# A change to a kernel

A Trainium2 kernel in raw Bass. Each change is traced through the code before it is run; then its result is given, and at the end why.

## The inputs

From the reference program:

~~~python
D_MODEL = 1024
BATCH = 1
SEQ = 512
DEPTH = 2
EPS = 1e-6
HEAD_DIM = 64
Q_BLOCK = 128
LRU_WIDTH = 512
LRU_BLOCKS = 8
LRU_BLOCK = LRU_WIDTH // LRU_BLOCKS
CONV_WIDTH = 4
LRU_C = 8.0
NSA_HEADS = 8
NSA_KV_GROUPS = 2
NSA_HPG = NSA_HEADS // NSA_KV_GROUPS
CMP_LEN = 32
CMP_STRIDE = 16
CMP_HIDDEN = 128
SLC_LEN = 64
SLC_TOPN = 8
WIN = 512
FORCE_SCORE = 1e4
DSA_HEADS = 16
DSA_KV_HEADS = 2
DSA_HPG = DSA_HEADS // DSA_KV_HEADS
IDX_HEADS = 8
IDX_DIM = 64
IDX_TOPK_MAX = 256
D_FF = -(-8 * D_MODEL // (3 * 256)) * 256
NSA_Q = NSA_HEADS * HEAD_DIM
NSA_KV = NSA_KV_GROUPS * HEAD_DIM
IN0_SIZES = (LRU_WIDTH, LRU_WIDTH, NSA_Q, NSA_KV, NSA_KV, NSA_KV, NSA_KV, NSA_KV, NSA_KV, NSA_HEADS * 3)
IN0 = sum(IN0_SIZES)
MIX0 = LRU_WIDTH + NSA_Q
IN1_SIZES = (DSA_HEADS * HEAD_DIM, DSA_KV_HEADS * HEAD_DIM, DSA_KV_HEADS * HEAD_DIM, IDX_HEADS * IDX_DIM, IDX_DIM, IDX_HEADS)
IN1 = sum(IN1_SIZES)
MIX1 = DSA_HEADS * HEAD_DIM
A_WIDTH = D_MODEL // 2
CHUNK = 128
BLOCK = 128
def setup_inputs(seed=0):
    out = dict(first_inputs(seed))
    for name, value in second_inputs(seed + 1).items():
        if name != "x":
            out[name + "_2"] = value
    return out
def setup_inputs(seed=0):
    import zlib
    import numpy as np
    out = dict(_drawn_inputs(seed))
    spreads = {}
    factors = {'l0_norm_mix': 3.32,
     'l0_norm_ffn': 2.95,
     'l0_mod_b': 2.993,
     'l0_conv_b': 4.936,
     'l0_lru_ba': 8.0,
     'l0_lru_bx': 8.0,
     'l0_cmp_pe_k': 7.447,
     'l0_cmp_w1_k': 2.783,
     'l0_cmp_w2_k': 2.684,
     'l1_norm_mix': 3.877,
     'l1_norm_ffn': 2.92,
     'l1_mod_b': 4.042,
     'even_norm_g_2': 3.423,
     'even_b_in_2': 3.221,
     'even_v_ln_g_2': 8.0,
     'even_v_ln_b_2': 8.0,
     'even_b_s_2': 6.364,
     'even_conv_b_2': 3.26,
     'even_conv_ln_g_2': 16.002,
     'even_conv_ln_b_2': 16.433,
     'odd_norm_g_2': 8.0,
     'ffn_norm_g_2': 3.054,
     'ffn_conv_b_2': 3.133,
     'final_norm_g_2': 8.092}
    for name, (base, spread) in spreads.items():
        noise = np.random.default_rng([zlib.crc32(name.encode()), seed]).standard_normal(out[name].shape)
        drawn = base * np.exp(spread * noise) if base else spread * noise
        out[name] = jnp.asarray(drawn.astype(out[name].dtype))
    for name, factor in factors.items():
        out[name] = (out[name] * factor).astype(out[name].dtype)
    return out
~~~

## The kernel

This version passes the check below. Parts that the changes do not touch are left out, as marked.

~~~python
from contextlib import ExitStack
import numpy as np
import concourse.bass as bass
from concourse import mybir
F32 = mybir.dt.float32
F32R = mybir.dt.float32r
ALU = mybir.AluOpType
ACT = mybir.ActivationFunctionType
AX_X = mybir.AxisListType.X
P = 128
D = 1024
T = 512
KB = D // P
QB = T // P
HD = 64
# ... lines 16 to 26 left out
IDX_HEADS = 8
TAPS_LRU, TAPS_CONV, TAPS_FFN = 4, 31, 3
RING = 4
LRU_C = 8.0
IDX_SCALE = HD ** -0.5
# ... lines 32 to 39 left out
P_KS, P_KW, P_VS, P_VW = range(P_AGATE + LC, P_AGATE + LC + 4)
P_OUT0 = P_VW + 1
P_FFN0 = P_OUT0 + KB
P_QI = P_FFN0 + FFN_PANELS
P_V1 = P_QI + 4
P_KI = P_V1 + 2
P_Q1 = P_KI + 1
P_K1 = P_Q1 + KB
P_OUT1 = P_K1 + 1
P_FFN1 = P_OUT1 + KB
P_AG = P_FFN1 + FFN_PANELS
P_V2 = P_AG + 8
P_U = P_V2 + 4
P_OUT2 = P_U + 4
P_TAP = P_AG + 4
TAPS_WITH = {P_TAP + _n: taps for _n, taps in enumerate((2, 2, 2, 2, 2, 4, 2, 4, 4, 2))}
POOL_TAPS = sum(TAPS_WITH.values())
PE_TAPS = 18
DONE_ORDER = (0, 3, 2, 1)
P_FFN2 = P_OUT2 + KB
P_Q3 = P_FFN2 + FFN_PANELS
P_K3 = P_Q3 + KB
P_V3 = P_K3 + KB
P_OUT3 = P_V3 + KB
P_FFN3 = P_OUT3 + KB
N_PANELS = P_FFN3 + FFN_PANELS
assert all(p % 2 == 0 for p in (P_VS, P_V1, P_V2, P_V3))
MOD = 6 * KB
BATCHES = KB // 2
MOD_FIRST = 4 * BATCHES
PAIRS = (2 * MOD - MOD_FIRST) // 2
MOD_UNTIL = P_FFN0 + 2 * (2 * 8 + KB)
def summed(m):
    return BATCHES + m + 1
def pairs_used(q):
    return BATCHES + (q - MOD_FIRST) // 2
PAIR_AT = {}
for _p in range(MOD_UNTIL):
    if _p % 2 or _p in (P_AGATE, P_OUT0, P_OUT0 + 2):
        PAIR_AT[_p] = len(PAIR_AT)
assert len(PAIR_AT) == PAIRS and P_FFN0 % 2 == 0
# ... lines 81 to 87 stand in the diff
AT_ATTENTION = MOD_FIRST + 2 * (PAIR_AT[P_OUT0 - 1] + 1)
COLS = {}
_at = 0
for _name, _n in [
    ("c", KB), ("g0mix", KB), ("g0ffn", KB), ("g1mix", KB), ("g1ffn", KB), ("modb", 2 * MOD),
    ("lconv", TAPS_LRU * LC), ("lconvb", LC), ("ba", LC), ("bx", LC), ("lam", LC),
    ("final1", KB), ("even", KB), ("bu", 4), ("bga", 4), ("bgg", 4), ("cconv", TAPS_CONV * 4), ("cconvb", 4),
    ("clng", 4), ("clnb", 4), ("odd", KB), ("ffn2", KB), ("ffn3", KB),
    ("fw2", TAPS_FFN * 2 * FC), ("fb2", 2 * FC), ("fw3", TAPS_FFN * 2 * FC), ("fb3", 2 * FC), ("final2", KB),
]:
    COLS[_name] = _at
    _at += _n
N_COLS = _at
def build(nc, A):
    with ExitStack() as ctx:
        base = (nc.sbuf_base + 63) // 64 * 64
        place = [base]
        def sb(name, shape, dt=F32, at=None):
            size = int(np.prod(shape[1:])) * 4
            where = place[0] if at is None else at
            if at is None:
                place[0] += (size + 63) // 64 * 64
            return nc.alloc_sbuf_tensor_at(name, list(shape), dt, offset=where)
        def sem(name):
            return ctx.enter_context(nc.semaphore(name))
        bank = [ctx.enter_context(nc.psum_tensor(f"bank{n}", [P, 512], F32)) for n in range(8)]
        MODBANK = bank[7]
        FIRST_BANK = [bank[7], bank[4], bank[3], bank[7]]
        CHAIN = bank[6]
        x = sb("x", [P, KB, T])
        hx = place[0]
        h_hi = sb("h_hi", [P, KB, T], F32R)
        h_lo = sb("h_lo", [P, KB, T], F32R)
        raw = sb("raw", [P, RING, KB * P])
        mx = place[0] + 2 * RING * KB * P * 4
        w_hi = sb("w_hi", [P, RING, KB * P], F32R)
# ... lines 124 to 137 left out
        mask = sb("mask", [P, QB, T])
# ... lines 139 to 147 left out
        small = sb("small", [P, QB, 24])
# ... lines 149 to 202 left out
        iacc = v("iacc", [P, QB - 1, T], 0)
        irel = v("irel", [P, 4, T], 12)
# ... lines 205 to 274 left out
        pt_odd = sem("pt_odd")
        pv_done = sem("pv_done")
        factor_ready = sem("factor_ready")
        weights_ready = sem("weights_ready")
        ot_hi = sem("ot_hi")
        ot_lo = sem("ot_lo")
        spexp = sem("spexp")
        conv_ready = sem("conv_ready")
        lgate_done = sem("lgate_done")
        lsig_ready = sem("lsig_ready")
        ltanh_ready = sem("ltanh_ready")
        lsqrt_ready = sem("lsqrt_ready")
        ldecay_ready = sem("ldecay_ready")
        agelu_ready = sem("agelu_ready")
        y_ready = sem("y_ready")
        y_hi = sem("y_hi")
        y_lo = sem("y_lo")
        hid_done = sem("hid_done")
        blocks_ready = sem("blocks_ready")
        hid_ready = sem("hid_ready")
        cmp_done = sem("cmp_done")
        cmp_ready = sem("cmp_ready")
        gate_done = sem("gate_done")
        gate_split = sem("gate_split")
        gate_sig = sem("gate_sig")
        gate_turned = sem("gate_turned")
        hid_turned = sem("hid_turned")
        hid_copied = sem("hid_copied")
        cs_added = sem("cs_added")
        scanned = sem("scanned")
        cs_done = sem("cs_done")
        cmax_ready = sem("cmax_ready")
        cexp_ready = sem("cexp_ready")
        cpt_done = sem("cpt_done")
        cpt_copied = sem("cpt_copied")
        cscaled = sem("cscaled")
# ... lines 311 to 316 stand in the diff
        tap_added = sem("tap_added")
        gate_scaled = sem("gate_scaled")
        sg_ready = sem("sg_ready")
        bias_added = sem("bias_added")
        u_ready = sem("u_ready")
        v_gelu = sem("v_gelu")
        var_ready = sem("var_ready")
        vstd_ready = sem("vstd_ready")
        vln_ready = sem("vln_ready")
        mix_done = sem("mix_done")
        mean_done = sem("mean_done")
        centred = sem("centred")
        cn_ready = sem("cn_ready")
        diag_ready = sem("diag_ready")
        rb4_ready = sem("rb4_ready")
        pe_taps_done = sem("pe_taps_done")
        chunk3_ready = sem("chunk3_ready")
        conv_done = sem("conv_done")
        dev_squares = sem("dev_squares")
        rot_copied = sem("rot_copied")
        rot_done = sem("rot_done")
        def taps_beside(p):
            start = 1 + sum(n for q, n in TAPS_WITH.items() if q < p)
            return range(start, start + TAPS_WITH.get(p, 0))
        def diag(k):
            return diag16[:, k, :] if k < 16 else diag_rest[:, k - 16, :]
        TAP_BANK = (7, None, 6, 5)
        PE_TAP_BANK, MEAN_BANK = 4, 7
        DEV_BANK = (6, 5, 4, 7)
        block = ctx.enter_context(nc.Block())
        def col(name, n=0):
            at = COLS[name] + n
            return cols[:, at:at + 1]
        one, zero = plain[:, 0:1], plain[:, 1:2]
        H_OF = {0: 0, 1: 1, 2: 2, 3: 3, 5: 4, 7: 5, 8: 6, 9: 7}
        SQ_AT = [KB * (r - (r > 6)) for r in range(12)]
# ... lines 353 to 355 left out
        first, second = (h_hi, h_lo), (g_hi, g_lo)
# ... lines 357 to 365 left out
            return col({4: "final1", 7: "ffn2", 8: "odd", 9: "ffn3", 10: "final2"}[r], k)
        def shift(r, k):
            if r < 4:
                at = (r // 2) * MOD + (0 if r % 2 == 0 else 3 * KB) + k
                return modv[:, at:at + 1]
            return zero
        def out_gate(layer, ffn, n):
            if layer < 2:
                at = layer * MOD + (5 if ffn else 2) * KB + n
                return modv[:, at:at + 1]
            return one
        TURNS = ((QB - 1, 0), (QB - 2, 1))
        PAIRS0 = [(i, c, br) for both in TURNS for c in range(4) for br in (1, 2) for i in both]
        PAIRS1 = [(i, c, 0) for both in TURNS for c in range(KB) for i in both]
        N_PAIR = len(PAIRS1)
        assert len(PAIRS0) == N_PAIR
        def rows_of(b):
            return slice(HD * b, HD * b + HD)
        def q_of(run, pair, b):
            i, c, _ = pair
            return (q0, q1, q3)[run][rows_of(b), c, P * i:P * i + P]
        def k_of(run, pair, b):
            i, c, br = pair
            n = P * (i + 1)
            if run == 0:
                return (ksT, kwT)[br - 1][rows_of(b), 0:n]
            return k1[rows_of(b), 0:n] if run == 1 else k3[rows_of(b), c, 0:n]
        def place_of(pair, b):
            c = pair[1]
            return 2 * c + b
        def v_of(run, pair, b, j):
            _, c, br = pair
            if run == 0:
                return vtok0[:, j, P * (br - 1) + HD * b:P * (br - 1) + HD * b + HD]
            if run == 1:
                return v1t[:, j, HD * b:HD * b + HD]
# ... lines 402 to 407 stand in the diff
        FIRST_OUT = (4, 0, 0)
        def group_of(run, n):
            return n // GROUP[run]
        def group_ended(run, n):
            return n >= 0 and n % GROUP[run] == GROUP[run] - 1
        def blocks_of(run, n, of):
            i = PAIRS1[n][0]
            both = sorted(TURNS[0] if i in TURNS[0] else TURNS[1])
            assert both[0] == min(PAIRS0[n][0], PAIRS0[n ^ 1][0])
            return of[:, both[0]:both[1] + 1:both[1] - both[0], :]
        def place_in_group(run, n):
            i = (PAIRS0, PAIRS1, PAIRS1)[run][n][0]
            return P * (1 if i >= QB // 2 else 0)
        def group_bank(run, n):
            return bank[4 + group_of(run, n) % 2]
        def row_of(n, b, w):
            return prob[:, PROB_SLOT[n % PROB_STEPS], b, 0:w]
        def out_block(run, n, of):
            k = FIRST_OUT[run] + (PAIRS0, PAIRS1, PAIRS1)[run][n][1]
            return blocks_of(run, n, of[:, k, :].rearrange("p (i t) -> p i t", i=QB))
        def out_landed(run, k):
            return OT_AT[run] + GROUPS[run] // 2 + k - FIRST_OUT[run] + 1
        def odd_by_scalar(run, n):
            return run == 0 and n % 2 == 0 or run == 1 and n < N_PAIR // 2
        SCORE_BANKS = ((0, 1, 6), (0, 1, 6, 7), (0, 1, 6, 7))
        PROB_SLOT = (0, 2, 3, 1)
        def score_bank(run, n, b):
            own = SCORE_BANKS[run]
            return bank[4 + b] if n == 0 else bank[own[(2 * n + b - 2) % len(own)]]
        @block.sync
        def _(sp_):
            def load_raw(p, slot=None, after=None):
                if after is not None:
                    sp_.wait_ge(lo_ready, after)
                sp_.dma_start(raw[:, p % RING if slot is None else slot, :], A["panels"][p])\
                    .then_inc(raw_landed[p % RING if slot is None else slot], 16)
# ... lines 444 to 472 left out
            for p in range(p_first + 4 * n, N_PANELS):
                load_raw(p, after=p - RING + 1)
        @block.gpsimd
        def _(pool):
            def split_lo(p, slot):
                pool.wait_ge(hi_ready, p + 1)
                pool.tensor_tensor(w_lo[:, slot, :], raw[:, slot, :], w_hi[:, slot, :].bitcast(F32), ALU.subtract)\
                    .then_inc(lo_ready, 1)
            def split_from(p0, n):
                if n >= RING:
                    with pool.Fori(0, n // RING) as it:
                        for j in range(RING):
                            split_lo(it * RING + (p0 + j), (p0 + j) % RING)
                for p in range(p0 + n // RING * RING, p0 + n):
                    split_lo(p, p % RING)
            def weights(run, n):
                at = N_PAIR * run + n
                w, u = P * ((PAIRS0, PAIRS1, PAIRS1)[run][n][0] + 1), 2 * at % 64
                both = prob[:, PROB_SLOT[n % PROB_STEPS], :, 0:w]
                pool.wait_ge(factor_ready, at + 1)
                pool.tensor_tensor(both, both, stat[:, 2, u:u + 2].rearrange("p (b o) -> p b o", o=1)
                                   .broadcast_to((P, 2, w)), ALU.mult).then_inc(weights_ready, 1)
            def attention(run):
                for n in range(1 if run in EARLY else 0, N_PAIR):
                    weights(run, n)
                    if run == 0 and n in (8, 9, 10, 11):
                        recurrence_low(n - 8)
            def recurrence_low(c):
                pool.wait_ge(y_hi, c + 1)
                of = (2, 3, 0, 1)[c]
                pool.tensor_tensor(h_lo[:, of, :], ya[:, of, :], h_hi[:, of, :].bitcast(F32), ALU.subtract).then_inc(y_lo, 1)
            for n in range(KB // 2):
                pool.wait_ge(squares_ready, 2 * n + 2)
                pool.tensor_tensor(sq0[:, 2 * n, :], sq0[:, 2 * n, :], sq0[:, 2 * n + 1, :], ALU.add).then_inc(two_added, 1)
            split_from(0, P_OUT0 + 2)
# ... lines 508 to 514 stand in the diff
            pool.affine_select(out=wsT[:, :, :], in_=wsT[:, :, :], compare_op=ALU.is_ge, fill=0.0, base=0,
                               pattern=[[0, 8], [1, P]], channel_multiplier=-1).then_inc(ws_masked, 1)
            split_from(P_AG, P_TAP + RING - P_AG)
            for p in range(P_TAP + RING, P_OUT2 + RING):
                split_lo(p, p % RING)
                for k in taps_beside(p - RING):
                    pool.wait_ge(tap_made, k)
                    pool.tensor_tensor(cout[:, 1, :], cout[:, 1, :], tapped[:, k % 2, :], ALU.add).then_inc(tap_added, 1)
                    pool.drain()
            split_from(P_OUT2 + RING, P_OUT3 + 2 - P_OUT2 - RING)
            weights(2, 0)
            split_from(P_OUT3 + 2, 2)
            attention(2)
            split_from(P_OUT3 + RING, N_PANELS - P_OUT3 - RING)
        @block.tensor
        def _(pe):
            def three(out, w_h, w_l, m_h, m_l, start, stop):
                pe.matmul(out, w_h, m_h, start=start, stop=False)
                pe.matmul(out, w_h, m_l, start=False, stop=False)
                return pe.matmul(out, w_l, m_h, start=False, stop=stop)
            def first_batch(n):
                pe.wait_ge(first_landed[n], 16)
                if n == 3:
                    pe.wait_ge(first_added, 1)
                for k in range(KB):
                    pe.matmul(FIRST_BANK[n][:, 0:1], first_mods[n][:, 0, P * k:P * k + P], csil[:, k:k + 1],
                              start=(k == 0), stop=(k == KB - 1))
                pe.wait_ge(mod_summed, n + 1)
                for w in range(1, 4):
                    m = pe.matmul(FIRST_BANK[n][:, w:w + 1], modsum[:, w, :], ones[:, 0:1], start=True, stop=True)
                m.then_inc(mod_used, 1)
            def mod_pair(m, summed_value, column, slot):
                pe.wait_ge(mod_summed, summed_value)
                for w in range(2):
                    last = pe.matmul(column(w), modsum[:, slot + w, :], ones[:, 0:1], start=True, stop=True)
                last.then_inc(mod_used, 1)
# ... lines 551 to 565 left out
            def panel(p, slot, m_hi, m_lo, nk=KB, moving=None):
                pe.wait_ge(lo_ready, p + 1)
                if not isinstance(p, int) or p >= RING:
                    pe.wait_ge(bank_free, p - RING + 1)
                for k in range(nk):
                    if moving is not None:
                        pe.wait_ge(moving[0], moving[1] + k + 1)
                    wh, wl = w_hi[:, slot, P * k:P * k + P], w_lo[:, slot, P * k:P * k + P]
                    m = three(bank[slot][:, :], wh, wl, m_hi[:, k, :], m_lo[:, k, :], k == 0, k == nk - 1)
                m.then_inc(panel_done, 1)
# ... lines 576 to 587 left out
            def panels(p0, n, m_hi, m_lo, nk=KB, moving=None, mods=False):
                with pe.Fori(0, n // 4) as it:
                    for j in range(4):
                        panel(it * 4 + (p0 + j), (p0 + j) % RING, m_hi, m_lo, nk, moving if j == 0 else None)
                        if mods and j % 2:
                            m = PAIR_AT[p0 + j]
                            q = MOD_FIRST + 2 * m
                            mod_pair(m, it * 2 + summed(m), lambda w: mod_column(it * 4 + (q + w)), 2 * (m % 2))
                for p in range(p0 + n // 4 * 4, p0 + n):
                    panel(p, p % RING, m_hi, m_lo, nk)
                    if mods:
                        with_mods(p)
# ... lines 600 to 645 left out
            def ffn(layer, p0, r):
                f, p = FC * layer, p0
                up, down = UP_FROM[layer], DOWN_FROM[layer]
                for n, size in enumerate(PARTS):
                    begun = 0
                    if n == 0 and r in FOLDED:
                        panel(p, p % RING, *up, moving=(h_lo_ready, KB * H_OF[r]))
                        column_sums(r)
                        panel(p + 1, (p + 1) % RING, *up)
                        spread(r, bank[5], QB)
                        begun = 2
                    elif n == 0:
                        by_k(p, *up, KB * H_OF[r], range(KB))
                        panel(p + 3, (p + 3) % RING, *up)
# ... lines 660 to 662 left out
                    panels(p + begun, 2 * size - begun, *up, mods=p < MOD_UNTIL)
                    p += 2 * size
                    if layer == 1 and n == len(PARTS) - 1:
                        panels(p, KB, *down, size, moving=(f_lo_ready, f))
                    else:
                        two_first(p, *down, size, f)
                        panels(p + 2, KB - 2, *down, size, mods=p < MOD_UNTIL)
# ... lines 670 to 749 left out
            by_k(0, h_hi, h_lo, 0, (0, 1, 2, 3))
            first_batch(2)
            first_batch(3)
            by_k(0, h_hi, h_lo, 0, (4, 5, 6, 7))
# ... lines 754 to 770 left out
            def gate_products():
                pe.wait_ge(gate_split, 2)
                for k in range(KB):
                    m = three(bank[5][0:24, :], wg_hi[:, k, :], wg_lo[:, k, :], h_hi[:, k, :], h_lo[:, k, :],
# ... lines 775 to 803 left out
            for p in range(3, P_VS):
                panel(p, p % RING, h_hi, h_lo)
# ... lines 806 to 812 left out
                elif p == 5:
                    pe.wait_ge(lsig_ready, 2)
                    gate_products()
                elif p == 6:
                    pe.wait_ge(gate_sig, 1)
                    hidden(1)
                elif p == 7:
                    pe.wait_ge(hid_ready, 2)
                    lru_gates(1)
                elif p == 8:
                    pe.wait_ge(lsig_ready, 4)
                    hidden_and_gates_turned()
                elif p == 9:
                    pe.wait_ge(hid_copied, 1)
                    second_layer()
                elif p == 10:
                    pe.wait_ge(cmp_ready, 1)
                    pe.wait_ge(bank_free, P_AGATE)
                    compressed_scores()
                elif p == 11:
                    pe.wait_ge(cs_added, 1)
                    lru_gates(2)
                elif p == 12:
                    pe.wait_ge(lsig_ready, 6)
                    lru_gates(3)
                elif p == 14:
                    pe.wait_ge(lsig_ready, 8)
                    pe.wait_ge(cscaled, 1)
                    compressed_turned()
            def last_panels():
                token_panels(P_VS)
                with_mods(P_VS)
                with_mods(P_VW)
                pe.wait_ge(bank_free, P_OUT0)
            pe.wait_ge(bank_free, P_VS)
            pe.wait_ge(cpt_copied, 2)
            attention(0, P_OUT0, last_panels)
            for p in range(P_OUT0 + 2, P_OUT0 + KB):
                panel(p, p % RING, h_hi, h_lo)
                with_mods(p)
            rstd(1)
            ffn(0, P_FFN0, 1)
            rstd(2)
            by_k(P_QI, h_hi, h_lo, KB * H_OF[2], range(KB))
            panel(P_QI + 3, (P_QI + 3) % RING, h_hi, h_lo)
# ... lines 858 to 872 stand in the diff
            rstd(3)
            ffn(1, P_FFN1, 3)
            for k_range in (range(KB - 1), range(KB - 1, KB)):
                for p in (P_AG, P_AG + 1):
                    slot = p % RING
                    if k_range[0] == 0:
                        pe.wait_ge(lo_ready, p + 1)
                        pe.wait_ge(bank_free, p - RING + 1)
                    for k in k_range:
                        pe.wait_ge(h_lo_ready, KB * H_OF[5] + k + 1)
                        m = three(bank[slot][:, :], w_hi[:, slot, P * k:P * k + P], w_lo[:, slot, P * k:P * k + P],
                                  h_hi[:, k, :], h_lo[:, k, :], k == 0, k == KB - 1)
                    if k_range[0]:
                        m.then_inc(panel_done, 1)
            column_sums_twice()
            def k_blocks(p, ks, ready):
                slot = p % RING
                if ks[0] == 0:
                    pe.wait_ge(lo_ready, p + 1)
                    pe.wait_ge(bank_free, p - RING + 1)
                for k in ks:
                    if ready:
                        pe.wait_ge(y_lo, LC + k + 1)
                    m = three(bank[slot][:, :], w_hi[:, slot, P * k:P * k + P], w_lo[:, slot, P * k:P * k + P],
                              h_hi[:, k, :], h_lo[:, k, :], k == 0, k == KB - 1)
                    if k == KB - 1:
                        m.then_inc(panel_done, 1)
            k_blocks(P_AG + 2, range(4), False)
            spread(4, bank[5], QB)
            spread(5, bank[6], 5 * QB)
            k_blocks(P_AG + 2, range(4, KB), False)
            panels(P_AG + 3, 5, h_hi, h_lo)
            def taps_of_chunk3(ks):
                pe.wait_ge(diag_ready, 1)
                pe.wait_ge(rb4_ready, 1)
                pe.wait_ge(bank_free, P_V2)
# ... lines 909 to 923 left out
            for p in range(P_U, P_OUT2):
                panel(p, p % RING, h_hi, h_lo)
# ... lines 926 to 959 left out
            panels(P_OUT2 + 4, KB - 4, h_hi, h_lo)
            ffn(2, P_FFN2, 7)
            for p in range(P_Q3, P_V3):
                panel(p, p % RING, g_hi, g_lo, moving=(h_lo_ready, KB * H_OF[8]) if p == P_Q3 else None)
                if p == P_Q3:
                    column_sums(8)
                elif p == P_Q3 + 1:
# ... lines 967 to 975 left out
            panels(P_OUT3 + 2, KB - 2, g_hi, g_lo)
# ... lines 977 to 979 left out
        def _(act):
            def split_hi(p, slot=None, landed=None):
# ... lines 982 to 988 left out
                act.activation(w_hi[:, slot, :], raw[:, slot, :], ACT.Copy).then_inc(hi_ready, 1)
            def split_hi_loop(it, p):
                split_hi(it * 4 + p, p % RING, it * 16 + 16 * (p // RING + 1))
            def square(r, n, src, scale=1.0):
                if n >= 2:
                    act.wait_ge(squares_added, ADD_AT[r] + n - 1)
                act.activation(sq[:, n % 2, :], src, ACT.Square, scale=scale).then_inc(squares_ready, 1)
            def take_root(r, width=D):
# ... lines 997 to 1002 left out
                act.activation(root[:, 0:QB], of, ACT.Sqrt, bias=EPS, scale=1.0 / width).then_inc(root_ready, 1)
            def h_high(r):
                for k in range(KB):
# ... lines 1006 to 1008 left out
                    act.activation(h_hi[:, k, :], tn[:, k % 2, :], ACT.Identity, bias=shift(r, k)).then_inc(h_hi_ready, 1)
# ... lines 1010 to 1016 left out
            def project_folded(p0, r):
                for n in range(KB):
                    act.wait_ge(bank_free, p0 + n + 1)
                    act.activation(FOLD_IN[r][0][:, n, :], x[:, n, :], ACT.Copy, scale=gain(r, n)).then_inc(h_hi_ready, 1)
# ... lines 1021 to 1026 left out
            def ffn(layer, p0, r):
                f, p = FC * layer, p0
                for part, size in enumerate(PARTS):
                    with act.Fori(0, size // 2) as it:
                        for a in range(2):
# ... lines 1032 to 1041 left out
                            act.activation(DOWN_FROM[layer][0][:, it * 2 + a, :], prod[:, a, :], ACT.Copy).then_inc(f_hi_ready, 1)
# ... lines 1043 to 1049 left out
                    elif layer in (0, 3):
# ... lines 1051 to 1054 left out
            def exponentials(run, n):
                w = P * ((PAIRS0, PAIRS1, PAIRS1)[run][n][0] + 1)
                for b in range(2):
                    u = 2 * (N_PAIR * run + n) + b
                    row = row_of(n, b, w)
                    act.wait_ge(masked_ready, u + 1)
                    act.activation(row, row, ACT.Exp, bias=stat[:, 0, u % 64:u % 64 + 1], scale=-1.0,
                                   accum_out=stat[:, 1, u % 64:u % 64 + 1]).then_inc(exp_ready, 1)
            def attention(run):
                pairs_, at = (PAIRS0, PAIRS1, PAIRS1)[run], N_PAIR * run
                def copy_even(n):
# ... lines 1066 to 1069 left out
                    act.activation(probT[:, 2 * (n % 2), 0:w], bank[2][:, 0:w], ACT.Copy).then_inc(pt_even, 1)
                    if odd_by_scalar(run, n):
                        act.wait_ge(pt_done, 2 * (at + n) + 2)
                        act.activation(probT[:, 2 * (n % 2) + 1, 0:w], bank[3][:, 0:w], ACT.Copy).then_inc(pt_odd, 1)
                def recurrence_high(c):
                    act.wait_ge(y_ready, c + 1)
                    of = (2, 3, 0, 1)[c]
                    act.activation(h_hi[:, of, :], ya[:, of, :], ACT.Copy).then_inc(y_hi, 1)
                def out_high(n):
                    act.wait_ge(pv_done, at + n + 1)
                    act.activation(out_block(run, n, OUT_IN[run][0]),
                                   group_bank(run, n)[:, 0:2 * P].rearrange("p (i t) -> p i t", i=2), ACT.Copy)\
# ... lines 1082 to 1100 left out
            act.activation(sp[:, 1, :], sp[:, 0, :], ACT.Exp, scale=-1.0).then_inc(spexp, 1)
# ... lines 1102 to 1107 left out
            for j in range(QB):
                m = act.activation(root[:, j:j + 1], bank[j][:, 0:1], ACT.Sqrt, bias=EPS, scale=1.0 / D)
# ... lines 1110 to 1118 left out
            def copy_out(p):
# ... lines 1120 to 1124 left out
                elif p < P_KS:
# ... lines 1126 to 1128 left out
                act.activation(out, bank[p % RING][:, :], ACT.Copy).then_inc(bank_free, 1)
# ... lines 1130 to 1137 left out
            def lru_decays(cs):
                for c in cs:
# ... lines 1140 to 1142 left out
                    act.activation(decay[:, c % 2, :], rt[:, c, 0:T], ACT.Exp, scale=sp[:, 2, c:c + 1]).then_inc(ldecay_ready, 1)
                for c in cs:
                    act.wait_ge(ldecay_ready, c + 1)
                    act.activation(rt[:, c, 0:T], rt[:, c, 0:T], ACT.Tanh, scale=sp[:, 5, c:c + 1]).then_inc(ltanh_ready, 1)
# ... lines 1147 to 1149 left out
            for p in range(P_OUT0):
                if p == 2:
                    act.wait_ge(small_landed, 16)
                    act.activation(wg_hi[:, :, :], w_small[:, :, :], ACT.Copy).then_inc(gate_split, 1)
                elif p == 4:
                    hidden_gelu(0)
                elif p == 5:
                    lru_sigmoids(0)
                elif p == 6:
                    act.wait_ge(gate_done, 1)
                    act.activation(gT[0:24, :], bank[5][0:24, :], ACT.Sigmoid).then_inc(gate_sig, 1)
                elif p == 7:
                    hidden_gelu(1)
                    act.dma_start(mask[:, :, :], A["causal"]).then_inc(masks_landed, 16)
                elif p == 8:
                    lru_sigmoids(1)
                elif p == 9:
                    lru_decays((0, 1))
                elif p == 12:
                    act.wait_ge(cmax_ready, 1)
                    act.activation(cprob[:, :, :, :], cprob[:, :, :, :], ACT.Exp, scale=SCALE).then_inc(cexp_ready, 1)
                    lru_sigmoids(2)
                elif p == 13:
                    lru_sigmoids(3)
                elif p == 15:
                    act.wait_ge(cpt_done, 1)
                    for half in range(2):
                        act.activation(cpT[:, half, :, :], bank[4 + half][:, :].rearrange("p (i t) -> p i t", i=QB), ACT.Copy)\
                            .then_inc(cpt_copied, 1)
                    lru_decays((2, 3))
                elif p == 16:
                    act.wait_ge(bank_free, P_AGATE + LC)
                    for c in range(LC):
                        act.activation(ya[:, c, :], ya[:, c, :], ACT.Gelu_apprx_tanh).then_inc(agelu_ready, 1)
                if P_Q0 <= p < P_VS:
                    copy_out(p)
                if p == P_VS:
                    exponentials(0, 0)
                split_hi(p + RING)
            act.wait_ge(panel_done, P_OUT0)
            attention(0)
            project(P_OUT0, 1)
            take_root(1)
            h_high(1)
            ffn(0, P_FFN0, 1)
            take_root(2)
# ... lines 1196 to 1211 stand in the diff
            act.dma_start(bs[:, :, :], A["bs"]).then_inc(layer2_landed, 16)
            project(P_OUT1, 3)
            take_root(3)
            h_high(3)
            ffn(1, P_FFN1, 3)
            take_root(4)
            act.wait_ge(scaled_ready, 1)
            act.activation(root[:, 3 * QB:4 * QB], root[:, 2 * QB:3 * QB], ACT.Sqrt, bias=EPS, scale=1.0 / D)\
                .then_inc(root_ready, 1)
            act.wait_ge(rstd_ready, 5)
            act.activation(rb4[:, :], bank[5][:, :], ACT.Copy).then_inc(rb4_ready, 1)
            def make_taps(p):
                for k in taps_beside(p):
                    if k == 1:
                        act.wait_ge(pad_ready, 1)
                    if k > 2:
                        act.wait_ge(tap_added, k - 2)
                    act.activation(tapped[:, k % 2, :], pad[:, 1, k:k + T], ACT.Copy, scale=col("cconv", 4 * k + 1))\
                        .then_inc(tap_made, 1)
            for c in range(4):
                split_hi(P_AG + 2 * c + RING)
                make_taps(P_AG + 2 * c)
                p = P_AG + 2 * c + 1
                act.wait_ge(panel_done, p + 1)
                if c >= 2:
                    act.wait_ge(bank_free, p - 3)
                act.wait_ge(gate_scaled, c + 1)
                act.activation(sg[:, c % 2, :], bank[p % RING][:, :], ACT.Sigmoid, bias=col("bgg", c)).then_inc(sg_ready, 1)
                split_hi(p + RING)
                make_taps(p)
                if c == 1:
                    for k in range(PE_TAPS):
                        m = act.activation(diag(k), ident[:, :], ACT.Copy, scale=col("cconv", 4 * k + 3))
                    m.then_inc(diag_ready, 1)
            for p in range(P_V2, P_U):
# ... lines 1247 to 1254 left out
            act.activation(cout[:, 3, :], bank[PE_TAP_BANK][:, :], ACT.Copy).then_inc(chunk3_ready, 1)
# ... lines 1256 to 1262 left out
            for c in range(4):
                act.wait_ge(y_ready, LC + c + 1)
                act.activation(h_hi[:, c, :], ysp[:, c % 2, :], ACT.Copy).then_inc(y_hi, 1)
# ... lines 1266 to 1269 left out
            for j in range(QB):
                m = act.activation(root[:, j:j + 1], bank[DEV_BANK[j]][:, 0:1], ACT.Sqrt, bias=EPS, scale=1.0 / 512)
            m.then_inc(root_ready, 1)
            for c in range(4):
                act.wait_ge(cn_ready, c + 1)
                act.activation(h_hi[:, 4 + c, :], ysp[:, c % 2, :], ACT.Silu, bias=col("clnb", c))
# ... lines 1276 to 1278 left out
            act.dma_start(mask[:, :, :], A["dilated"]).then_inc(masks_landed, 16)
            take_root(7)
            ffn(2, P_FFN2, 7)
            for p in range(P_Q3, P_V3):
# ... lines 1283 to 1288 left out
                for half in range(4):
                    of = half ^ 1
                    m = act.activation(rot[32 * half:32 * half + 32, n % 2, :], bank[p % RING][32 * of:32 * of + 32, :],
                                       ACT.Copy)
# ... lines 1293 to 1310 left out
        def _(dve):
            MUL, ADD, SUB = ALU.mult, ALU.add, ALU.subtract
# ... lines 1313 to 1368 left out
            def norm_h(r, after_rstd=None):
# ... lines 1370 to 1373 left out
                def low(k):
                    dve.wait_ge(h_hi_ready, at + k + 1)
                    dve.scalar_tensor_tensor(out=h_lo[:, k, :], in0=tn[:, k % 2, :], scalar=shift(r, k),
                                             in1=h_hi[:, k, :].bitcast(F32), op0=ADD, op1=SUB).then_inc(h_lo_ready, 1)
# ... lines 1378 to 1439 left out
            def ffn(layer, p0, r):
# ... lines 1441 to 1446 left out
                for part, size in enumerate(PARTS):
# ... lines 1448 to 1481 left out
                    elif layer in (0, 3):
# ... lines 1483 to 1486 left out
            def masked(run, n, b):
# ... lines 1488 to 1492 left out
                dve.tensor_tensor_reduce(row_of(n, b, w), score_bank(run, n, b)[:, 0:w], mask[:, i, 0:w],
                                         -SCALE, HIGHEST, ADD, ALU.min, stat[:, 0, u % 64:u % 64 + 1])\
                    .then_inc(masked_ready, 1)
            def invert(run, n):
# ... lines 1497 to 1501 left out
                if run == 0:
                    i, c, br = PAIRS0[n]
                    gate = small[:, i, :].rearrange("p (b c n) -> p c n b", b=2, n=3)[:, c, br, :]
# ... lines 1505 to 1507 left out
            def attention(run, beside=None, times=0):
# ... lines 1509 to 1523 left out
                for n in range(N_PAIR):
# ... lines 1525 to 1538 left out
                    elif run == 1 and n < half:
# ... lines 1540 to 1639 left out
            def first_h(n):
# ... lines 1641 to 1654 left out
                for k in (2 * n, 2 * n + 1):
                    dve.wait_ge(h_hi_ready, k + 1)
                    dve.scalar_tensor_tensor(out=h_lo[:, k, :], in0=tn[:, k % 2, :], scalar=shift(0, k),
                                             in1=h_hi[:, k, :].bitcast(F32), op0=ADD, op1=SUB).then_inc(h_lo_ready, 1)
# ... lines 1659 to 1709 left out
            def turned_copies():
# ... lines 1711 to 1713 left out
                dve.tensor_copy(small[:, :, :], bank[5][:, 0:P].rearrange("p (j n) -> p j n", n=32)[:, :, 0:24])
# ... lines 1715 to 1739 left out
            def compressed_factors():
# ... lines 1741 to 1747 left out
                for i in range(QB):
                    gates = small[:, i, :].rearrange("p (b c n) -> p c b n", b=2, n=3)[:, :, :, 0]
# ... lines 1750 to 1757 left out
            for p in range(P_OUT0):
# ... lines 1759 to 1764 left out
                elif p == 2:
                    dve.wait_ge(gate_split, 1)
                    dve.tensor_tensor(wg_lo[:, :, :], w_small[:, :, :], wg_hi[:, :, :].bitcast(F32), SUB).then_inc(gate_split, 1)
                elif p == 9:
                    turned_copies()
                elif p == 10:
                    diagonals()
                elif p == 11:
                    compressed_max()
                elif p == 13:
                    compressed_factors()
                if p + AHEAD < P_OUT0:
# ... lines 1777 to 1780 left out
                elif p == P_VW:
                    invert(0, 0)
                    dve.wait_ge(bank_free, P_VS)
                    copy_tokens(P_VS, vtok0, 0)
                if p == 3:
                    dve.memset(kdiag[:, :], 0.0)
                    dve.memset(vdiag[:, :, :], 0.0)
                elif p == 10:
                    lru_scan(0)
                elif p == 12:
                    lru_scan(1)
                elif p == 16:
                    dve.wait_ge(masks_landed, 16)
                    masked(0, 0, 0)
                    masked(0, 0, 1)
                    lru_scan(2)
                    lru_scan(3)
                    recurrence_gated(2)
                    recurrence_gated(3)
            add_mods(MOD_FIRST, AT_ATTENTION)
            attention(0, sum_in_steps)
            project(0, P_OUT0, 1)
            add_mods(AT_ATTENTION, MOD)
            set_gains(1)
            norm_h(1)
            sum_mods(P_FFN0 + 1)
            ffn(0, P_FFN0, 1)
            add_mods(MOD, 2 * MOD)
            set_gains(2)
            set_gains(3)
            norm_h(2)
            for p in range(P_QI, P_V1):
                copy_out(p, qi[:, p - P_QI, :])
            panel_ready(P_V1 + 1)
            for half in range(2):
                both = tokens_of(P_V1, half)
                dve.tensor_copy(small[:, 2 * half:2 * half + 2, 0:IDX_HEADS], both[:, :, P:P + IDX_HEADS])
# ... lines 1818 to 1825 stand in the diff
                dve.drain()
                dve.scalar_tensor_tensor(out=score, in0=irel[:, n % 4, 0:w], scalar=small[:, i, hh:hh + 1],
                                         in1=mask[:, i, 0:w] if hh == 0 else score, op0=MUL, op1=ADD)\
                    .then_inc(idx_added, 1)
            dve.drain()
# ... lines 1831 to 1836 stand in the diff
                dve.match_replace(out=score, in_to_replace=best, in_values=score, imm_value=TAKEN)
                dve.drain()
                if n == TOPK // 8 - 1:
                    dve.tensor_scalar(mask[:, i, 0:P * (i + 1)], score, TAKEN / 1.5, NEG, ALU.is_gt, MUL)
            for _n in range(PICKED_FIRST):
                pick()
            dve.drain()
            attention(1, pick if picks else None, len(picks))
            project(1, P_OUT1, 3)
            norm_h(3)
            ffn(1, P_FFN1, 3)
            rstd_twice()
            dve.tensor_copy(rb[:, :], bank[6][:, :])
            both_inverse = root[:, 5 * QB:6 * QB]
            def norm_x(k):
                dve.scalar_tensor_tensor(out=x[:, k, :], in0=x[:, k, :], scalar=gain(4, k), in1=rb4[:, :],
                                         op0=MUL, op1=MUL)
            dve.memset(pad[:, :, 0:TAPS_CONV - 1], 0.0)
            dve.wait_ge(layer2_landed, 48)
            left = {0: list(range(TAPS_CONV)), 1: list(range(1 + POOL_TAPS, TAPS_CONV)), 2: list(range(TAPS_CONV)),
                    3: list(range(PE_TAPS, TAPS_CONV))}
            undrained, done = set(), []
            def conv_taps(n, chunks):
                for _n in range(n):
                    open_ = [c for c in chunks if left[c]]
                    if not open_:
                        return
                    c = max(open_, key=lambda c_: (c_ not in undrained, len(left[c_])))
                    if c in undrained:
                        dve.drain()
                        undrained.clear()
                    undrained.add(c)
                    k = left[c].pop(0)
                    part = cout[:, 1, :] if c == 1 else bank[TAP_BANK[c]][:, :]
                    if c == 1 and k == 1 + POOL_TAPS:
                        dve.wait_ge(tap_added, POOL_TAPS)
# ... lines 1873 to 1940 left out
            def mix_low(c):
                dve.wait_ge(y_hi, LC + c + 1)
                dve.tensor_tensor(h_lo[:, c, :], ysp[:, c % 2, :], h_hi[:, c, :].bitcast(F32), SUB).then_inc(y_lo, 1)
# ... lines 1944 to 1977 left out
            def conv_low(c):
                dve.wait_ge(y_hi, LC + 4 + c + 1)
                dve.tensor_tensor(h_lo[:, 4 + c, :], ysp[:, c % 2, :], h_hi[:, 4 + c, :].bitcast(F32), SUB)\
# ... lines 1981 to 2045 left out
def laid_out(a):
# ... lines 2047 to 2058 left out
    index_weights[:, 0:IDX_HEADS] = w[:, 1856:1864]
# ... lines 2060 to 2071 left out
    out = {"panels": np.concatenate(parts)}
    assert out["panels"].shape[0] == N_PANELS
# ... lines 2074 to 2142 left out
~~~

## The check

Each version is built for the chip and then run in the instruction-level simulator with its race detector on. The run must end, and the outputs must be finite and agree with the reference within bounds. A version can fail by a data race, a semaphore race, a deadlock, NaN or inf, wrong values, a read of memory that it has not written, or a refusal by the build. The simulator fills memory that was never written with NaN and refuses most reads of bytes that still belong to an earlier tile. The race detector takes semaphore waits and drains, with what follows from them, as order. Queue order serves between TensorE's matmuls and transposes, except in the row-tile case below; on another engine it does not order a compute instruction's write after an earlier compute instruction's read, whatever the distance. It also counts as data races, when nothing orders them, two engines on one PSUM bank and 32-partition quadrant, reads included; two matmuls from different row tiles of one tiling mode into one bank and quadrant; and two Pool instructions in which different Q7 cores both read or both write the same 16 partitions, the cores being counted from each operand's start partition. A wait on an engine's compute instruction covers its earlier compute instructions. Most reads of SBUF or PSUM bytes last written under another tensor's name are refused, padding included.

## Change 1, to the kernel above

~~~diff
--- before.py
+++ after.py
@@ -81,7 +81,7 @@
 IN_ATTENTION = (P_OUT0, P_OUT0 + 1, P_OUT0 + 2)
 PROB_STEPS = 4
 SCORES_AHEAD = 3
-PICKED_FIRST = 34
+PICKED_FIRST = 40
 STEP_AT = (*range(4, 12), *range(14, 22), *range(24, 32))
 def sum_slot(m):
     return 4 if m == PAIR_AT[IN_ATTENTION[2]] else 2 * (m % 2)
@@ -311,6 +311,8 @@
         idx_done = sem("idx_done")
         relu_ready = sem("relu_ready")
         idx_added = sem("idx_added")
+        idx_pool_added = sem("idx_pool_added")
+        idx_scaled = sem("idx_scaled")
         ws_masked = sem("ws_masked")
         pad_ready = sem("pad_ready")
         tap_made = sem("tap_made")
@@ -402,6 +404,8 @@
             at = HD * place_of(pair, b)
             return v3t[:, j, at:at + HD]
         EARLY = (0, 2)
+        INDEX = [(i, c) for i in reversed(range(1, QB)) for c in range(IDX_HEADS // 2)]
+        FIRST_INDEX = IDX_HEADS // 2
         GROUP = (4, 2, 2)
         GROUPS = [N_PAIR // size for size in GROUP]
         OT_AT = [sum(GROUPS[:run]) for run in range(3)]
@@ -508,7 +512,17 @@
             weights(0, 0)
             split_from(P_OUT0 + 2, 2)
             attention(0)
-            split_from(P_OUT0 + RING, P_OUT1 - P_OUT0)
+            split_from(P_OUT0 + RING, P_Q1 - P_OUT0)
+            for p in range(P_Q1, P_OUT1):
+                split_lo(p + RING, (p + RING) % RING)
+                for n in (2 * (p - P_Q1), 2 * (p - P_Q1) + 1):
+                    if n < 2 * len(INDEX) - IDX_HEADS:
+                        i, hh = INDEX[(n + IDX_HEADS) // 2][0], n % IDX_HEADS
+                        score = iacc[:, i - 1, 0:P * (i + 1)]
+                        pool.wait_ge(idx_scaled, n + 1)
+                        pool.drain()
+                        pool.tensor_tensor(score, irel[:, n % 4, 0:P * (i + 1)],
+                                           mask[:, i, 0:P * (i + 1)] if hh == 0 else score, ALU.add).then_inc(idx_pool_added, 1)
             attention(1)
             split_from(P_OUT1 + RING, P_AG - P_OUT1 - RING)
             pool.wait_ge(layer2_landed, 48)
@@ -858,15 +872,20 @@
             token_panels(P_V1)
             panel(P_KI, P_KI % RING, h_hi, h_lo)
             pe.wait_ge(bank_free, P_Q1)
-            for m in range((QB - 1) * IDX_HEADS // 2):
-                i, c = m // (IDX_HEADS // 2) + 1, m % (IDX_HEADS // 2)
+            def index_scores(m):
+                i, c = INDEX[m]
                 if m >= 2:
                     pe.wait_ge(relu_ready, 2 * m - 2)
                 for b in range(2):
                     rows_ = slice(HD * b, HD * b + HD)
                     pe.matmul(bank[4 + 2 * (m % 2) + b][:, 0:P * (i + 1)], qi[rows_, c, P * i:P * i + P],
                               kiT[rows_, 0:P * (i + 1)], start=True, stop=True).then_inc(idx_done, 1)
-            panels(P_Q1, KB + 1, h_hi, h_lo)
+            for m in range(FIRST_INDEX):
+                index_scores(m)
+            for p in range(P_Q1, P_OUT1):
+                panel(p, p % RING, h_hi, h_lo)
+                if FIRST_INDEX + p - P_Q1 < len(INDEX):
+                    index_scores(FIRST_INDEX + p - P_Q1)
             pe.wait_ge(bank_free, P_OUT1)
             attention(1, P_OUT1)
             panels(P_OUT1 + 2, KB - 2, h_hi, h_lo)
@@ -1196,16 +1215,27 @@
             h_high(2)
             for p in range(P_QI, P_Q1):
                 split_hi(p + RING)
-            for n in range((QB - 1) * IDX_HEADS):
-                w = P * (n // IDX_HEADS + 2)
+            def index_relu(n):
+                i, hh = INDEX[n // 2][0], n % IDX_HEADS
+                row = irel[:, n % 4, 0:P * (i + 1)]
                 act.wait_ge(idx_done, n + 1)
-                if n >= 4:
+                if 4 <= n < IDX_HEADS + 4:
                     act.wait_ge(idx_added, n - 3)
-                act.activation(irel[:, n % 4, 0:w], bank[4 + n % 4][:, 0:w], ACT.Relu, scale=IDX_SCALE).then_inc(relu_ready, 1)
+                elif n >= 4:
+                    act.wait_ge(idx_pool_added, n - IDX_HEADS - 3)
+                act.activation(row, bank[4 + n % 4][:, 0:P * (i + 1)], ACT.Relu, scale=IDX_SCALE).then_inc(relu_ready, 1)
+                if n >= IDX_HEADS:
+                    act.drain()
+                    act.activation(row, row, ACT.Copy, scale=small[:, i, hh:hh + 1]).then_inc(idx_scaled, 1)
+            for n in range(IDX_HEADS):
+                index_relu(n)
             for p in range(P_Q1, P_OUT1):
                 act.wait_ge(panel_done, p + 1)
                 act.activation(q1[:, p - P_Q1, :] if p < P_K1 else k1[:, :], bank[p % RING][:, :], ACT.Copy).then_inc(bank_free, 1)
                 split_hi(p + RING)
+                for n in (IDX_HEADS + 2 * (p - P_Q1), IDX_HEADS + 2 * (p - P_Q1) + 1):
+                    if n < 2 * len(INDEX):
+                        index_relu(n)
             attention(1)
             act.dma_start(wsT[:, :, :], A["wsT"]).then_inc(layer2_landed, 16)
             act.dma_start(rows[:, :, :], A["rows"]).then_inc(layer2_landed, 16)
@@ -1818,8 +1848,8 @@
                 dve.tensor_copy(v1t[:, 2 * half:2 * half + 2, :], both[:, :, 0:P]).then_inc(bank_free, 1)
             copy_out(P_KI, kiT[:, :])
             dve.drain()
-            for n in range((QB - 1) * IDX_HEADS):
-                i, hh = n // IDX_HEADS + 1, n % IDX_HEADS
+            for n in range(IDX_HEADS):
+                i, hh = QB - 1, n
                 w = P * (i + 1)
                 score = iacc[:, i - 1, 0:w]
                 dve.wait_ge(relu_ready, n + 1)
@@ -1831,6 +1861,8 @@
             picks = [(i, n) for i in reversed(range(1, QB)) for n in range(TOPK // 8)]
             def pick():
                 i, n = picks.pop(0)
+                if n == 0 and i < QB - 1:
+                    dve.wait_ge(idx_pool_added, IDX_HEADS * (QB - 1 - i))
                 score, best = iacc[:, i - 1, 0:P * (i + 1)], top8[:, n % 3, :]
                 dve.max(best, score)
                 dve.drain()
~~~

### Trace

1. Hunks in order.
   - `PICKED_FIRST` goes from 34 to 40.
   - Two semaphores are added: `idx_pool_added` and `idx_scaled`.
   - `INDEX` lists (i, c) with i = 3, 2, 1 and c = 0..3, twelve entries. `FIRST_INDEX` = 4.
   - Pool: the split run ends at `P_Q1 + RING`. Nine unrolled splits follow, with sixteen adds into `iacc` from `irel` and `mask`.
   - PE: `index_scores(0..3)`, then nine panels with `index_scores(4..11)` between them. Banks 4 to 7.
   - ACT: eight relus first, then two per q1 panel, with an in-place scaled copy on `irel`.
   - DVE: index adds only for i = 3. `pick` waits on `idx_pool_added`.

2. Panel accounting on Pool. The old run split `P_OUT0+4` up to `P_OUT1+3`. The new run stops at `P_Q1+3`, and the loop splits `P_Q1+4` to `P_OUT1+3`, since p runs over nine values. The following `split_from(P_OUT1 + RING, ...)` continues without gap or overlap, so `lo_ready` still counts panels in order. The slots are `(p + RING) % RING`, as before.

3. PE banks. Pair m writes banks 4+2(m%2) and the next one; the last user was m-2, whose relus are numbers 2m-4 and 2m-3. The wait `relu_ready, 2 * m - 2` covers them: m=2 needs 2, m=4 needs 6, m=11 needs 20. The panels use `bank[slot]`, banks 0 to 3, so the two streams share no bank. For the hand-over to attention, `score_bank` at n=0 is bank 4+b. PE first waits `bank_free, P_OUT1`, which ACT's ninth copy raises after relus 22 and 23 of the eighth trip. ACT's reads of banks 4 to 7 are therefore finished.

4. `irel` slots, n%4. Could a relu overwrite a row still being read?
   - n=4 to 11 wait `idx_added, n - 3`. At n=8 the value is 5, DVE's add of n=4 on slot 0; at n=11 it is 8, the last DVE add.
   - n=12 waits `idx_pool_added, n - IDX_HEADS - 3` = 1, Pool's add 0, which read relu 8 in slot 0. n=23 waits 12, Pool's add 11, relu 19, slot 3.
   Every reuse has the exact count.

5. ACT within one row. The Relu writes `row` and raises `relu_ready`; the Copy then reads and rewrites it. `act.drain()` stands between them. DVE only reads rows for n below 8, where no in-place copy runs, and Pool waits `idx_scaled`, raised by the Copy. `relu_ready` from n=8 on serves only PE, whose concern is the PSUM read, already complete.

6. The scale operand `small[:, i, hh:hh+1]` is written by a DVE `tensor_copy`. Is ACT ordered behind it? ACT at n=8 has waited `idx_added` >= 5, a DVE increment issued after those copies and after `dve.drain()`. A wait on a compute instruction covers the engine's earlier compute instructions. A [128,1] scale on an ACTIVATE Copy is legal; the Trainium skill says scale may be a per-partition pointer operand, and `col("cconv", ...)` is already used that way.

7. Pool adds. n=0 gives `INDEX[4]`, i=2, hh=0: `irel[:, 0, 0:384]` plus `mask[:, 2, 0:384]` into `iacc[:, 1]`. n=7 gives `INDEX[7]`, i=2, hh=7. n=8 gives i=1, hh=0, width 256. n=15 gives i=1, hh=7. ACT's n=8 to 23 use `INDEX[n // 2][0]`: 2 for 8 to 15, 1 for 16 to 23, the same rows and heads. The read of `score` written by the previous add is behind `pool.drain()`. All operands are SBUF starting at partition 0, so each Q7 core keeps its own partitions.

8. `mask` on Pool. Pool never waits `masks_landed` itself. DVE did (`p == 16`), ACT waited on a later DVE add, and Pool waits on ACT's `idx_scaled`, so the order follows through the chain. The same chain orders Pool's first write to `iacc` after earlier DVE, ACT and PE uses of those bytes, since ACT also waited `idx_done`.

9. `pick` writes `iacc` and, at its last round, `mask[:, i, ...]`. For i=3 both belong to DVE alone, and Pool reads only rows 2 and 1 of the mask. For i=2 DVE waits `idx_pool_added` >= 8; for i=1 it waits 16. `IDX_HEADS * (QB - 1 - i)` gives 8 and 16, exactly the ends of Pool's two groups. The wait at n == 0 holds for later rounds.

10. Deadlock over the four engines. PE finishes `index_scores(3)` after relus 0 to 3; relus 4 to 7 need DVE adds 1 to 4, which need only earlier relus.
   - First trip: PE panel `P_Q1`, then m=4, needing `relu_ready` 6, and eight relus come before ACT's panel loop. ACT waits `panel_done`, frees the bank, splits `P_Q1+4`, then relus 8 and 9 with `idx_added` 5 and 6. Pool splits `P_Q1+4`, then adds at `idx_scaled` 1 and 2.
   - Middle trip, offset 4: PE m=8 needs `relu_ready` 14, given by ACT's offset 2. ACT's n=16 and 17 need `idx_pool_added` 5 and 6, Pool's offset 2. Pool's offset 4 needs ACT's offset 4.
   - Last trips: offset 7 does m=11, relus 22 and 23, adds 14 and 15. Offset 8 has no index work on any engine: 4+8 is not below 12, 24 is not below 24, and 16 is not below 16.
   The raw load for p+4 follows `lo_ready` p+1, four Pool trips back. Each dependence points backward; DVE blocked in `pick` is not needed by the q1 loop, where ACT frees the banks. No cycle appears.

11. Picks and `PICKED_FIRST`. TOPK's definition is left out. If it is 128, there are 48 picks; 40 reach i=1, so DVE has waited for all sixteen Pool adds before `attention(1)`, and 8 remain for `beside`. How they are spread is left out, but it takes `len(picks)` as an argument. The unfinished rows belong to the second `TURNS` group, (2, 1).

12. Longer lifetimes. `irel`, `qi` and `kiT` now live while ACT writes `q1` and `k1`. Do those views share bytes? `iacc` is at place 0 and `irel` at 12; the other places are left out, so this stays open without evidence of an overlap. `iacc` already lived through the q1 loop, because picks used it into attention.

13. Values. Relu with `IDX_SCALE`, then multiply by the weight in fp32, then add: the same products and head order as the DVE form. With hh=0 the mask is added first, as before. The selection sees the same arithmetic up to rounding.

14. Weighing. No printed line leaves an access unordered or a count short. The riskiest new access is Pool's update of `iacc` and its read of `mask` beside DVE's picks, closed by `dve.wait_ge(idx_pool_added, IDX_HEADS * (QB - 1 - i))`. The remaining doubt is the unseen placement of `q1` and `k1` against `irel`, `qi` and `kiT`. The forecast is that this version passes.

Verdict before the run: it passes the check (chance of passing: 79 in 100).

### Result

The version passed the check. It also gave the right result on a Trainium2 chip.

## Why change 1 passed

A near version failed with a data race:

~~~text
RaceCondition: Single-core race (core 0)
READ(irel_121) without proper synchronization with prior op WRITE(irel_121) which is Activation instruction #389, but this READ is only synchronized with Activation instructions through #384.
Prior Instruction I-11933 : ACT Activation wait:S[idx_added]>=5 out=[dt.float32@irel_121_set:[[2048, 128], [1, 384]]] in=[dt.float32@bank4_set:[[512, 128], [1, 384]], 0, 0.125, 0] func=ActivationFunctionType.Relu  update:S[relu_ready]++1
[cut]
~~~

From that version to this one:

~~~diff
--- before.py
+++ after.py
@@ -1226,4 +1226,5 @@
                 act.activation(row, bank[4 + n % 4][:, 0:P * (i + 1)], ACT.Relu, scale=IDX_SCALE).then_inc(relu_ready, 1)
                 if n >= IDX_HEADS:
+                    act.drain()
                     act.activation(row, row, ACT.Copy, scale=small[:, i, hh:hh + 1]).then_inc(idx_scaled, 1)
             for n in range(IDX_HEADS):
~~~

The place where it could most easily have broken is the new in-place pair on ACT. For n >= 8 the Relu writes `row`, and the next ACT instruction, `ACT.Copy` with `scale=small[:, i, hh:hh + 1]`, reads and rewrites the same bytes. `act.drain()` between them keeps it right.

The near version lacks only that drain. Its message names the Relu with `wait:S[idx_added]>=5`. Since the wait is `n - 3`, that is n=8, the first relu followed by a Copy: slot 0, `bank4`, width 384 for i=2. The reader is not named, but is likely that Copy. Pool's read of the row waits on `idx_scaled`, which the Copy itself raises, so it is covered.

The deciding rule is the check's: waits and drains give order, and queue position on ACT does not make a read see the previous write. The Trainium skill agrees in kind: it measured stale same-engine reads on VectorE, and a ScalarE accumulator output read stale as the next operation's `scale`. No chip run of the near version is shown.

The other hand-overs hold by exact counts: `idx_pool_added, n - IDX_HEADS - 3` for slot reuse, `idx_scaled, n + 1` for Pool, and 8 and 16 in `pick`.

The trace in hindsight. The deciding step is 5: it names the Relu and Copy on one row and the `act.drain()` that the near version lacks. Step 14 ranks Pool's `iacc` update as riskiest; that access is also closed, by the wait in `pick`. 

Step 11 rests on a guess at TOPK, whose definition is left out, and step 12 on left-out placements of `q1`, `k1`, `qi` and `kiT`. The pass settles step 12's doubt about overlap as far as the check and the chip run show. It does not confirm TOPK as 128.

To carry over. When a change adds an ACT instruction that reads what the ACT instruction just before it wrote, look for a drain or a semaphore wait between the two, even when both work in place on one row.
